# A change to a kernel

A Trainium2 kernel in raw Bass. Each change is traced through the code before it is run; then its result is given, and at the end why.

## The inputs

From the reference program:

~~~python
D_MODEL = 1024
BATCH = 1
SEQ = 256
DEPTH = 2
CHUNK = 64
Q_BLOCK = 128
MEM_LEN = 256
D_MIX = D_MODEL
DIFF_HEADS = 4
DIFF_HEAD_DIM = 64
DIFF_V_DIM = 2 * DIFF_HEAD_DIM
D_DIFF_QK = DIFF_HEADS * 2 * DIFF_HEAD_DIM
D_DIFF = DIFF_HEADS * DIFF_V_DIM
MLSTM_HEADS = 4
MLSTM_HEAD_DIM = 64
D_MLSTM = MLSTM_HEADS * MLSTM_HEAD_DIM
CONV_WIDTH = 4
S5_GROUP = 16
D_S5 = D_MIX - D_DIFF - D_MLSTM
S5_GROUPS = D_S5 // S5_GROUP
S5_STATE = 64
XATTN_HEADS = 4
D_FF = 2816
ROPE_THETA = 10000.0
LN_EPS = 1e-5
DN_ALPHA = (2 * DEPTH) ** 0.25
DN_BETA = (8 * DEPTH) ** -0.25
IN_WIDTHS = (D_DIFF_QK, D_DIFF_QK, D_DIFF,
             D_MLSTM, D_MLSTM, D_MLSTM, D_MLSTM,
             MLSTM_HEADS, MLSTM_HEADS,
             D_S5)
D_IN = sum(IN_WIDTHS)
kernel_name = "hybrid_diffattn_mlstm_s5_streaming_encoder"
~~~

The reference program's inputs, by name, type and shape:

~~~text
x: float32 [1, 256, 1024]
mem: float32 [1, 256, 1024]
ffn_w_gate: float32 [2, 2, 1024, 2816]
ffn_w_up: float32 [2, 2, 1024, 2816]
ffn_w_down: float32 [2, 2, 2816, 1024]
ln_g: float32 [2, 4, 1024]
ln_b: float32 [2, 4, 1024]
w_in: float32 [2, 1024, 2824]
conv_w: float32 [2, 4, 512]
conv_b: float32 [2, 512]
mlstm_gate_b: float32 [2, 8]
mlstm_norm_g: float32 [2, 256]
diff_lambda: float32 [2, 4, 64]
diff_norm_g: float32 [2, 128]
s5_a_re: float32 [2, 16, 64]
s5_a_im: float32 [2, 16, 64]
s5_log_step: float32 [2, 16]
s5_b_re: float32 [2, 16, 64, 16]
s5_b_im: float32 [2, 16, 64, 16]
s5_c_re: float32 [2, 16, 16, 64]
s5_c_im: float32 [2, 16, 16, 64]
s5_d: float32 [2, 256]
s5_glu_w: float32 [2, 256, 256]
s5_glu_b: float32 [2, 256]
w_out: float32 [2, 1024, 1024]
xattn_wq: float32 [2, 1024, 1024]
xattn_wkv: float32 [2, 1024, 2048]
xattn_wo: float32 [2, 1024, 1024]
~~~

## The kernel

This version passes the check below. Parts that the changes do not touch are left out, as marked.

~~~python
import math
from contextlib import ExitStack
import numpy as np
import concourse.bass as bass
from concourse import mybir
F32 = mybir.dt.float32
F32R = mybir.dt.float32r
I32 = mybir.dt.int32
ACT = mybir.ActivationFunctionType
ALU = mybir.AluOpType
AX = mybir.AxisListType.X
D = 1024
SEQ = 256
DEPTH = 2
FF = 2816
P = 128
KC = D // P
TT = SEQ // P
# ... lines 19 to 33 left out
        ("mid", 0): [(0, "K", 2), (0, "K", 3), (0, "V", 0), (0, "V", 1)],
        ("xattn", 0): [(0, "V", 2), (0, "V", 3)],
        ("ffn2", 0): [(1, "K", 0), (1, "K", 1)],
        ("next", 0): [(1, "K", 2), (1, "K", 3)],
        ("mix", 1): [(1, "V", 0), (1, "V", 1)],
        ("mid", 1): [],
        ("xattn", 1): [(1, "V", 2), (1, "V", 3)],
        ("ffn2", 1): [],
        ("next", 1): []}
def unit_order():
    order = []
    for l in range(DEPTH):
        order += [(l, "F0", i) for i in range(FFN_UNITS)]
        order += FILL["mix", l]
        order += [(l, "DV", 0), (l, "DV", 1), (l, "DQ", 0), (l, "DK", 0), (l, "SU", 0), (l, "MQ", 0), (l, "MK", 0),
                  (l, "DQ", 1), (l, "DK", 1), (l, "MM", 0), (l, "MM", 1)]
        mid = FILL["mid", l]
        order += mid[0:3] + [(l, "W", i) for i in range(4)] + mid[3:4] + [(l, "W", 4)]
        order += FILL["xattn", l]
        order += [(l, "WQ", i) for i in range(4)]
        order += [(l, "WO", i) for i in range(5)]
        order += FILL["ffn2", l]
        order += [(l, "F1", i) for i in range(FFN_UNITS)]
        order += FILL["next", l]
    return order
ORDER = unit_order()
UNIT = {key: u for u, key in enumerate(ORDER)}
KV_ORDER = {key: n for n, key in enumerate(k for k in ORDER if k[1] in ("K", "V"))}
# ... lines 62 to 68 stand in the diff
P_C, P_BT, P_DL, P_B = P_END, P_END + 512, P_END + 1024, P_END + 1280
P_COLS = P_B + 512
R_RAD, R_PHI, R_PLO, R_FRE, R_FIM, R_NLAM, R_LRE, R_LIM, R_END = 0, 8, 16, 24, 32, 40, 41, 49, 57
MAGIC = 12582912.0
MAGIC12 = 3072.0
TWO_PI = 6.2831850
DVE_LINKS, POOL_LINKS = 122, 44
def build(nc, x_in, mem_in, wg, wu, wd, ln_g, ln_b, w_in, w_out, wq, wkv, wo, par, const, out):
    wg_v = wg.rearrange("l s (c p) f -> (l s) p c f", p=P)
    wu_v = wu.rearrange("l s (c p) f -> (l s) p c f", p=P)
    wd_v = wd.rearrange("l s (c p) n -> (l s) c p n", p=P)
    win_v = w_in.rearrange("l (c p) n -> l p c n", p=P)
    wout_v = w_out.rearrange("l (c p) n -> l c p n", p=P)
    wq_v = wq.rearrange("l (c p) n -> l p c n", p=P)
    wkv_v = wkv.rearrange("l (c p) n -> l p c n", p=P)
    wo_v = wo.rearrange("l (c p) n -> l c p n", p=P)
    lng_v = ln_g.rearrange("l n d -> (l n) d")
    lnb_v = ln_b.rearrange("l n d -> (l n) d")
    ctx = ExitStack()
    with ctx:
        top = [(nc.sbuf_base + 31) // 32 * 32]
        def place(name, shape, dt, at=None):
            size = 4 * int(np.prod(shape[1:]))
            if at is None:
                at = top[0]
                top[0] += (size + 31) // 32 * 32
            return nc.alloc_sbuf_tensor_at(name, shape, dt, offset=at), at
        def sb(name, shape, dt=F32, at=None):
            return place(name, shape, dt, at)[0]
        kst = sb("kst", [P, K_END])
        X = sb("X", [P, TT, D])
        XH, xh_at = place("XH", [P, KC, SEQ], F32R)
        XL, xl_at = place("XL", [P, KC, SEQ], F32R)
# ... lines 102 to 108 left out
        F8, f8_at = place("F8", [P, 2048], F32)
        KT, kt_at = place("KT", [P, KC, SEQ], F32)
        V, v_at = place("V", [P, TT, D], F32)
        CH, ch_at = place("CH", [P, KC, SEQ], F32R)
        CL, cl_at = place("CL", [P, KC, SEQ], F32R)
        RQ, rq_at = place("RQ", [P, 2048], F32)
        DV, dv_at = place("DV", [P, TT, HEADS, P], F32)
        VA, va_at = place("VA", [P, TT, HEADS, 65], F32)
        SIGO, sigo_at = place("SIGO", [P, TT, 256], F32)
        CATA, cata_at = place("CATA", [P, TT, 512], F32)
        COUT, cout_at = place("COUT", [P, 4, SEQ], F32)
        UT = sb("UT", [P, 2, SEQ])
        PAR = sb("PAR", [P, P_END])
        PCB = sb("PCB", [P, 1024], F32, dv_at)
        PDL = sb("PDL", [P, 256], F32, sigo_at)
        iota = sb("IOTA", [P, STEPS], F32, sigo_at + 1024)
        CUR = sb("CUR", [P, R_END])
        GWH = sb("GWH", [P, KC, 8], F32R)
        GWL = sb("GWL", [P, KC, 8], F32R)
        KM = sb("KM", [P, TILES, P], F32, va_at)
        SM = sb("SM", [P, 224])
        ones_c = sb("ones_c", [P, 1])
        half_c = sb("half_c", [P, 8])
        HB = sb("HB", [P, TT, FB], F32, f8_at)
        SG = sb("SG", [P, TT, FB], F32, f8_at + 2048)
        HH = sb("HH", [P, 2, SEQ], F32R, f8_at + 4096)
        HL = sb("HL", [P, 2, SEQ], F32R, f8_at + 6144)
# ... lines 136 to 141 stand in the diff
        MEMX = sb("MEMX", [P, TT, D], F32, kt_at)
        DQT = sb("DQT", [P, 2, 2, SEQ], F32, rq_at)
        DKT = [sb("DKT0", [P, 2, 2, SEQ], F32, rq_at + 4096), sb("DKT1", [P, 2, 2, SEQ], F32, ch_at)]
        SDA = sb("SDA", [P, HEADS, 384], F32, xh_at)
        ZB = sb("ZB", [P, TT, 256], F32, xl_at)
        AQ = sb("AQ", [P, 4, P], F32, xl_at + 2048)
        DG = PAR[:, P_DG:P_DG + P]
        XP = sb("XP", [P, 2, 2, 256], F32, f8_at)
        XPT = sb("XPT", [P, 2, 2, 256], F32, f8_at + 4096)
        ZW = sb("ZW", [P, 2, 2, SEQ], F32, gb_at)
        ZT = sb("ZT", [P, 2, SEQ], F32, gb_at + 4096)
        ZS = sb("ZS", [P, 2, SEQ], F32, gb_at + 6144)
        ZG = sb("ZG", [P, 2, SEQ], F32, gb_at)
        TRIG = sb("TRIG", [P, 2, TILES, STEPS], F32, ch_at)
        EC, ESN = TRIG[:, 0], TRIG[:, 1]
        RADT = sb("RADT", [P, TILES, STEPS], F32, ch_at + 4096)
        CQ = sb("CQ", [P, 2, TILES, TAPS + 1, 32], F32, ch_at + 6144)
        assert cl_at == ch_at + 8192 and cout_at == cata_at + 4096
        EF = sb("EF", [P, TILES, STEPS], F32, rq_at)
        EW = sb("EW", [P, 256], F32, v_at + 6144)
        LB = sb("LB", [P, TAPS - 1, 512], F32, rq_at + 2048)
        PB = sb("PB", [P, TILES, 2, P], F32, cata_at)
        SW = sb("SW", [P, 512], F32, v_at)
        XG = sb("XG", [P, TT, D], F32, f8_at)
        HH2 = sb("HH2", [P, 2, SEQ], F32R, rq_at + 2048)
        HL2 = sb("HL2", [P, 2, SEQ], F32R, rq_at + 4096)
        RV = sb("RV", [HEADS, 2, SEQ], F32, v_at + 2048)
# ... lines 169 to 174 left out
        PS = ctx.enter_context(nc.psum_tensor("PS", [P, 8, 512], F32))
        Y = PS[:, 0:4, :].rearrange("p b n -> p (b n)").rearrange("p (t n) -> p t n", t=TT)
        def bank(b):
            return PS[:, b, :]
        ident = kst[:, K_ID:K_ID + P]
        tri = kst[:, K_TRI:K_TRI + P]
        cmask = kst[:, K_CM:K_CM + CHUNK].unsqueeze(1).to_broadcast([P, 2, CHUNK])
# ... lines 182 to 185 left out
        class Event:
            def __init__(self, name, per, first=0):
                self.sem, self.per, self.first = ctx.enter_context(nc.semaphore(name)), per, first
            def at(self, l, n):
                return l * self.per + (self.first + n)
# ... lines 191 to 195 left out
        const_rest = Event("const_rest", 0)
# ... lines 197 to 235 left out
        km_copied = Event("km_copied", 2)
        km_ready = Event("km_ready", 1)
        km_used = Event("km_used", 1)
        k_zero = Event("k_zero", 2)
        pad_zero = Event("pad_zero", 0)
        u4_low = Event("u4_low", 1)
        u4_high = Event("u4_high", 1)
        g4_low = Event("g4_low", 1)
        g4_high = Event("g4_high", 1)
        km_zero = Event("km_zero", 1)
        va_ones = Event("va_ones", 1)
        conv_first = Event("conv_first", 4)
        half_set = Event("half_set", 0)
        gw_hi = Event("gw_hi", 1)
        gw_lo = Event("gw_lo", 1)
        ut_ready = Event("ut_ready", 1)
        gate_done = Event("gate_done", 1)
        gate_tok = Event("gate_tok", 1)
        gateT_done = Event("gateT_done", 1)
        gate_read = Event("gate_read", 1)
        gate_abs = Event("gate_abs", 1)
        gate_log = Event("gate_log", 1)
        rows_ready = Event("rows_ready", 1)
        cols_done = Event("cols_done", 1)
        cols_read = Event("cols_read", 1)
        mbc_done = Event("mbc_done", 2)
        dv_read = Event("dv_read", TT)
        mm_read = Event("mm_read", TT)
# ... lines 264 to 270 stand in the diff
        bu_read = Event("bu_read", 2)
        state_ready = Event("state_ready", 2)
        state_used = Event("state_used", 2)
        gelu_done = Event("gelu_done", 1)
        glu_done = Event("glu_done", 1)
        glu_sig = Event("glu_sig", 1)
        c_hi_in = Event("c_hi_in", 1)
        c_hi = Event("c_hi", 1)
        c_lo = Event("c_lo", 1)
        kv_read = Event("kv_read", 0)
        decay_done = Event("decay_done", HEADS)
        ms_done = Event("ms_done", HEADS)
        msd_ready = Event("msd_ready", HEADS)
        num_done = Event("num_done", TT)
        num_read = Event("num_read", 1)
        den_part = Event("den_part", 5)
        ds_done = Event("ds_done", HEADS)
        ds_max = Event("ds_max", HEADS)
        dp_done = Event("dp_done", HEADS)
        daT_done = Event("daT_done", HEADS)
        daT_read = Event("daT_read", HEADS)
        do_done = Event("do_done", HEADS)
        dp_scale = Event("dp_scale", HEADS)
        dp_mixed = Event("dp_mixed", HEADS)
        do_read = Event("do_read", HEADS)
        ml_var = Event("ml_var", 1)
        ml_root = Event("ml_root", 1)
        a_var = Event("a_var", 2)
# ... lines 299 to 327 left out
        def _(sp):
# ... lines 329 to 386 left out
            for l in range(DEPTH):
# ... lines 388 to 392 left out
                load_cols(UNIT[l, "DK", 0], win_v, l, C_DK)
                load_cols(UNIT[l, "SU", 0], win_v, l, C_SU)
# ... lines 395 to 397 left out
                load_cols(UNIT[l, "DK", 1], win_v, l, C_DK + 256)
# ... lines 399 to 423 left out
        def _(pe):
# ... lines 425 to 431 left out
            def gate_up_tile(u, half, t, c0=0, c1=4):
# ... lines 433 to 435 left out
                for c in range(c0, c1):
                    k = 4 * half + c
                    mm = prod(bank(4 + t), XH[:, k, tok], XL[:, k, tok], wh[:, c, :], wl[:, c, :],
# ... lines 439 to 453 left out
            def rows_tile(u, chunks, ah, al, t, first, last):
# ... lines 455 to 458 left out
                for i, c in enumerate(chunks):
                    for half in range(2):
                        cols = slice(512 * half, 512 * half + 512)
                        mm = prod(bank(2 * t + half), ah[:, c, tok], al[:, c, tok], wh[:, i, cols], wl[:, i, cols],
                                  first and i == 0, last and i == n - 1)
                return mm
            def rows_half(u, chunks, ah, al, t, half, last):
# ... lines 466 to 470 left out
                for i, c in enumerate(chunks):
                    mm = prod(bank(2 * t + half), ah[:, c, tok], al[:, c, tok], wh[:, i, cols], wl[:, i, cols],
# ... lines 473 to 499 left out
            def ffn(l, s):
                b = UNIT[l, f"F{s}", 0]
                n = 3 * s
                if l == 0 and s == 0:
# ... lines 504 to 508 left out
                    for c in range(2):
                        nc.tensor.matmul(bank(4), XH[:, c, 0:P], wh[:, c, :], start=(c == 0), stop=False)
                        nc.tensor.matmul(bank(4), XL[:, c, 0:P], wh[:, c, :], start=False, stop=False)
                    pe.wait_ge(first_lo.sem, 1)
                    for c in range(2):
                        nc.tensor.matmul(bank(4), XH[:, c, 0:P], wl[:, c, :], start=False, stop=False)
# ... lines 515 to 526 left out
                if bare:
# ... lines 528 to 531 left out
                    for c in range(4):
                        nc.tensor.matmul(bank(5), XH[:, c, P:SEQ], wh[:, c, :], start=(c == 0), stop=False)
                        nc.tensor.matmul(bank(5), XH[:, c, P:SEQ], wl[:, c, :], start=False, stop=False)
                    pe.wait_ge(xT_lo.sem, xT_lo.at(l, 4 * n + 3))
                    for c in range(4):
                        mm = nc.tensor.matmul(bank(5), XL[:, c, P:SEQ], wh[:, c, :], start=False, stop=False)
# ... lines 538 to 599 left out
            def memory_unit(key, b, between=None):
                u = UNIT[key]
                if key[1] == "K":
                    form_b(u, b, MH, ML)
# ... lines 604 to 635 left out
            def form_b(u, b, mh, ml):
                unit_ready(u)
                form_b_half(u, b, mh, ml, 0)
                form_b_half(u, b, mh, ml, 1).then_inc(unit_used.sem, 1)
            def first_query(l):
# ... lines 641 to 644 left out
                for half in range(2):
                    cs = range(4 * half, 4 * half + 4)
                    pe.wait_ge(xT_hi.sem, xT_hi.at(l, 4 * 2 + 2 + half + 1))
                    for c in cs:
                        for f in range(2):
                            o, cols = PS[:, 4, f * SEQ:f * SEQ + SEQ], slice(f * P, f * P + P)
                            nc.tensor.matmul(o, wh[:, c, cols], XH[:, c, :], start=(c == 0 and f == 0), stop=False,
                                             skip_group_check=True)
                            nc.tensor.matmul(o, wl[:, c, cols], XH[:, c, :], start=False, stop=False,
                                             skip_group_check=True)
                    pe.wait_ge(xT_lo.sem, xT_lo.at(l, 4 * 2 + 2 + half + 1))
                    for c in cs:
                        for f in range(2):
                            o, cols = PS[:, 4, f * SEQ:f * SEQ + SEQ], slice(f * P, f * P + P)
                            mm = nc.tensor.matmul(o, wh[:, c, cols], XL[:, c, :], start=False, stop=(c == KC - 1),
                                                  skip_group_check=True)
                mm.then_inc(unit_used.sem, 1)
            def form_a_tile(u, half, b, ah, al, t):
# ... lines 663 to 665 left out
                for c in range(4):
                    k = 4 * half + c
                    mm = prod(bank(b + t), ah[:, k, tok], al[:, k, tok], wh[:, c, :], wl[:, c, :],
# ... lines 669 to 683 left out
            def s5_taps(l, f):
# ... lines 685 to 689 left out
                for j in range(BANDS):
                    i = 4 * f + j
                    for part in range(2):
                        o = 512 + part * 256 + i * 32
                        mm = nc.tensor.matmul(PS[0:32, 7, j * P:j * P + P], PCB[:, o:o + 32],
                                              CQ[:, part, i, 0:TAPS, :].rearrange("p a c -> p (a c)"),
                                              start=(part == 0), stop=(part == 1))
                mm.then_inc(km_done.sem, 1)
            def s5_in(l):
                pe.wait_ge(u4_low.sem, u4_low.at(l, 1))
                pe.wait_ge(u4_high.sem, u4_high.at(l, 1))
                for i in range(TILES):
                    for part in range(2):
                        o = part * 256 + (i % 4) * STEPS
                        mm = nc.tensor.matmul(PS[:, 4 + i // 4, o:o + STEPS], PB[:, i, part, :], U4[:, i, :],
# ... lines 705 to 713 left out
            def s5_out(l, b):
# ... lines 715 to 717 left out
                for i in range(4 * b, 4 * b + 4):
                    o = i * STEPS
                    for part in range(2):
                        mm = nc.tensor.matmul(PS[:, 2, o + 1:o + STEPS],
                                              CQ[:, part, i, 1:TAPS + 1, :].rearrange("p a c -> p (a c)"),
                                              ZW[:, b, part, (i % 4) * STEPS:(i % 4) * STEPS + STEPS - 1],
                                              start=False, stop=True, skip_group_check=True)
                mm.then_inc(state_used.sem, 1)
            def mlstm_scores(l, h):
                if h == 0:
                    pe.wait_ge(silu_done.sem, silu_done.at(l, 1))
                if h < 2:
                    pe.wait_ge(decay_done.sem, decay_done.at(l, 2 * h + 2))
                else:
                    pe.wait_ge(msd_ready.sem, msd_ready.at(l, h - 1))
                b = h % 2
                k = COUT[:, 2 + h // 2, :]
                q = QP[:, h // 2, h % 2, :]
                nc.tensor.matmul(PS[:, b, 0:256], k[:, 0:P], q[:, :], start=True, stop=True)
                nc.tensor.matmul(PS[:, b, 256:384], k[:, P:SEQ], q[:, P:SEQ], start=True, stop=True)\
                    .then_inc(ms_done.sem, 1)
            def mlstm_num(l):
                pe.wait_ge(msd_ready.sem, msd_ready.at(l, HEADS))
                for t in range(TT):
                    for h in range(HEADS):
                        o = PS[:, 2 + t, h * 65:h * 65 + 65]
                        if t == 0:
                            mm = nc.tensor.matmul(o, SDA[:, h, 0:P], VA[:, 0, h, :], start=True, stop=True)
                        else:
# ... lines 747 to 764 stand in the diff
                between()
                form_b_half(u, b, XH, XL, 1).then_inc(unit_used.sem, 1)
            def head_bank(h):
                return 4 if h == 2 else 6
            def diff_scores(l, h):
                b = head_bank(h)
                u = h // 2
                pe.wait_ge(roped.sem, roped.at(l, 2 * u + 2))
                if h == 1 or h == 3:
                    pe.wait_ge(do_read.sem, do_read.at(l, h // 2 + 1))
                for t in (0, 1):
                    k1 = P * (t + 1)
                    o = PS[:, b + 1 - t, 0:2 * k1].rearrange("p (m n) -> p m n", m=2)
                    nc.tensor.matmul(o, DQT[:, u, h % 2, t * P:t * P + P], DKT[u][:, h % 2, :, 0:k1], start=True, stop=False,
                                     skip_group_check=True)
                    mm = nc.tensor.matmul(o[:, :, k1 - CHUNK:k1], ident, cmask, start=False, stop=True,
                                          skip_group_check=True)
                mm.then_inc(ds_done.sem, 1)
            def diff_turn(l, h):
                b = head_bank(h)
                pe.wait_ge(dp_mixed.sem, dp_mixed.at(l, h + 1))
                for i in range(3):
                    mm = nc.tensor.transpose(PS[:, b, i * P:i * P + P], PR[:, 0, i * P:i * P + P], ident)
                mm.then_inc(daT_done.sem, 1)
            def diff_out(l, h):
                b = head_bank(h)
                pe.wait_ge(daT_read.sem, daT_read.at(l, h + 1))
                o = PS[:, b + 1, :]
                nc.tensor.matmul(o[:, 0:P], AT[:, 0:P], DV[:, 0, h, :], start=True, stop=True)
                nc.tensor.matmul(o[:, P:2 * P], AT[:, P:2 * P], DV[:, 0, h, :], start=True, stop=False)
                nc.tensor.matmul(o[:, P:2 * P], AT[:, 2 * P:3 * P], DV[:, 1, h, :], start=False, stop=True)\
                    .then_inc(do_done.sem, 1)
            def turn_cat(l, src, c0, b):
                for cc in range(2):
                    for t in range(TT):
                        c = c0 + cc
                        mm = nc.tensor.transpose(PS[:, b, cc * SEQ + t * P:cc * SEQ + t * P + P],
                                                 src[:, t, c * P:c * P + P], ident)
# ... lines 803 to 809 stand in the diff
                                                 (R_IN, R_NEG)[r][:, t * P:t * P + P], ident[0:4, 0:4])
                mm.then_inc(cols_done.sem, 1)
            def spread(l):
                pe.wait_ge(cols_read.sem, cols_read.at(l, 1))
                for i in range(2):
                    for hh in range(2):
                        h = 2 * i + hh
                        pick = ident[:, h:h + 1].to_broadcast([P, P])
                        nc.tensor.matmul(PS[:, i, hh * SEQ:hh * SEQ + SEQ], pick, GATES[:, :], start=True, stop=False,
                                         skip_group_check=True)
                        nc.tensor.matmul(PS[:, i, hh * SEQ:hh * SEQ + P], ident, tri, start=False, stop=True,
                                         skip_group_check=True)
                        nc.tensor.matmul(PS[:, 3, h * P:h * P + P], pick, GATES[:, P:SEQ], start=True, stop=False)
                        mm = nc.tensor.matmul(PS[:, 3, h * P:h * P + P], ident, tri, start=False, stop=True)
                    mm.then_inc(mbc_done.sem, 1)
            def mid(l, i, b):
                if i < len(FILL["mid", l]):
                    memory_unit(FILL["mid", l][i], b)
            def mix(l):
                pe.wait_ge(km_copied.sem, km_copied.at(l, 2))
                fill_around("mix", l, l, 1)
                turned(l, 1, 0)
                dv = UNIT[l, "DV", 0]
                unit_ready(dv)
                form_a_tile(dv, 0, 0, XH, XL, 0)
                turn_x(l, 1, 1)
                unit_ready(dv + 1)
                form_a_tile(dv + 1, 1, 0, XH, XL, 0)
                turned(l, 1, 1)
# ... lines 839 to 853 stand in the diff
                    mm = nc.tensor.matmul(PS[0:4, 3, g * SEQ:g * SEQ + SEQ], ident[:, 4 * g:4 * g + 4],
                                          GATES[:, :], start=True, stop=True)
# ... lines 856 to 875 stand in the diff
                form_a_tile(UNIT[l, "MM", 1], 1, 0, XH, XL, 0)
                cols(l)
                pe.wait_ge(g4_low.sem, g4_low.at(l, 1))
                pe.wait_ge(g4_high.sem, g4_high.at(l, 1))
                for f in range(2):
                    for c in range(2):
                        o = P_GLU + c * 256 + f * P
                        mm = nc.tensor.matmul(PS[:, 2, f * SEQ:f * SEQ + SEQ], PAR[:, o:o + P], UT[:, c, :],
                                              start=(c == 0), stop=(c == 1))
                mm.then_inc(glu_done.sem, 1)
                form_a_tile(UNIT[l, "MM", 1], 1, 0, XH, XL, 1).then_inc(unit_used.sem, 1)
                diff_turn(l, 1)
                diff_scores(l, 2)
                pe.wait_ge(glu_sig.sem, glu_sig.at(l, 1))
                mid(l, 0, 2)
                pe.wait_ge(mm_read.sem, mm_read.at(l, TT))
                spread(l)
                diff_out(l, 1)
                diff_turn(l, 2)
                mlstm_scores(l, 0)
                if FILL["mid", l]:
                    pe.wait_ge(decay_done.sem, decay_done.at(l, HEADS))
                    mid(l, 1, 3)
                mlstm_scores(l, 1)
                diff_out(l, 2)
                diff_scores(l, 3)
                mlstm_scores(l, 2)
                mlstm_scores(l, 3)
# ... lines 904 to 949 left out
                for i in range(2):
                    for half in range(2):
                        n = slice(512 * half, 512 * half + 512)
                        nc.tensor.matmul(bank(half), CH[:, 2 + i, 0:P], wh[:, i, n], start=False, stop=False)
                        nc.tensor.matmul(bank(half), CH[:, 2 + i, 0:P], wl[:, i, n], start=False, stop=False)
                pe.wait_ge(cat_lo.sem, cat_lo.at(l, 3))
                for i in range(2):
                    for half in range(2):
                        n = slice(512 * half, 512 * half + 512)
                        mm = nc.tensor.matmul(bank(half), CL[:, 2 + i, 0:P], wh[:, i, n], start=False, stop=(i == 1))
                mm.then_inc(y_half.sem, 1)
                rows_tile(w, [2, 3], CH, CL, 1, False, True).then_inc(unit_used.sem, 1)
            def xattn(l):
# ... lines 963 to 995 left out
                for i in range(4):
                    if i > 0:
                        form_b(UNIT[l, "WQ", i], 4 + i, XH, XL)
# ... lines 999 to 1037 left out
        def _(act):
# ... lines 1039 to 1052 left out
            def turned_half(l, n, t, half):
                act.wait_ge(xT_psum.sem, xT_psum.at(l, 4 * n + 2 * t + half + 1))
                copy(XH[:, 4 * half:4 * half + 4, t * P:t * P + P],
# ... lines 1056 to 1118 left out
                silu(0)
                act.wait_ge(unit_used.sem, 3 * j + UNIT[l, f"F{s}", 0] + 4)
                silu(1)
            def evac(l, event, n, dst, src, done, wait_used=None):
                if wait_used is None:
                    act.wait_ge(event.sem, event.at(l, n))
                else:
                    act.wait_ge(unit_used.sem, UNIT[wait_used] + 1)
                return copy(dst, src).then_inc(done.sem, 1)
            def kv_out(key, b):
                i = key[2]
                dst = KT[:, 2 * i:2 * i + 2, :] if key[1] == "K" else V[:, :, 256 * i:256 * i + 256]
                evac(0, None, 0, dst, PS[:, b, :].rearrange("p (f n) -> p f n", f=2), kv_read, key)
            def fill_out(where, l, i):
                if i < len(FILL[where, l]):
                    kv_out(FILL[where, l][i], (7, 3)[i])
            def taps_out(l, f):
                act.wait_ge(km_done.sem, km_done.at(l, f + 1))
                act.wait_ge(km_zero.sem, km_zero.at(l, 1))
                for tap in range(TAPS):
                    r = slice(32 * tap, 32 * tap + 32)
                    k = copy(KM[r, 4 * f:4 * f + 4, 32 * tap:P],
                             PS[0:32, 7, :].rearrange("p (j n) -> p j n", j=BANDS)[:, :, 0:P - 32 * tap])
                k.then_inc(km_copied.sem, 1)
            def head_bank(h):
                return 4 if h == 2 else 6
            def swap_copy(l, i):
                b = (6, 7, 4, 5)[i]
# ... lines 1147 to 1155 stand in the diff
                if half == 0:
                    act.wait_ge(bu_done.sem, bu_done.at(l, 2))
                for f in range(2 * half, 2 * half + 2):
                    w = P_CW + 4 * f + 3
                    nc.scalar.activation(COUT[:, f, :], PS[:, half, (f % 2) * SEQ:(f % 2) * SEQ + SEQ], ACT.Identity,
                                         bias=PAR[:, P_CB + f:P_CB + f + 1], scale=PAR[:, w:w + 1])\
                        .then_inc(conv_first.sem, 1)
            def decay(l, i):
                act.wait_ge(mbc_done.sem, mbc_done.at(l, 2))
                for h in range(2 * i, 2 * i + 2):
                    nc.scalar.activation(SDA[:, h, 0:SEQ], PS[:, i, (h % 2) * SEQ:(h % 2) * SEQ + SEQ], ACT.Exp, scale=-1.0,
                                         bias=SM[:, 184 + h:185 + h])
                    nc.scalar.activation(SDA[:, h, SEQ:384], PS[:, 3, h * P:h * P + P], ACT.Exp, scale=-1.0,
                                         bias=SM[:, 188 + h:189 + h]).then_inc(decay_done.sem, 1)
            def diff_exp(l, h):
                b = head_bank(h)
                act.wait_ge(ds_max.sem, ds_max.at(l, h + 1))
                if h >= 1:
                    act.wait_ge(daT_done.sem, daT_done.at(l, h))
                for m in range(2):
                    for t, (x, y) in enumerate(((0, P), (P, 384))):
                        k = 8 + 4 * (h % 2) + 2 * t + m
                        q = 48 + 4 * (h % 2) + 2 * m + t
                        o = m * (P + P * t)
                        e = nc.scalar.activation(PR[:, m, x:y], PS[:, b + 1 - t, o:o + P + P * t], ACT.Exp, scale=0.125,
                                                 bias=SM[:, k:k + 1], accum_out=SM[:, q:q + 1])
                e.then_inc(dp_done.sem, 1)
            def diff_turned(l, h):
# ... lines 1184 to 1236 left out
            def mix(l):
                split()
                split()
                for t in range(TT):
                    evac(l, None, 0, DV[:, t, :, :], bank(t).rearrange("p (h d) -> p h d", h=HEADS), dv_read, (l, "DV", 1))
# ... lines 1242 to 1246 left out
                evac(l, None, 0, UT[:, :, :].rearrange("p f (s k) -> p f k s", s=TAPS),
                     PS[:, 2, :].rearrange("p (f k s) -> p f k s", f=2, s=TAPS), ut_ready, (l, "SU", 0))
# ... lines 1249 to 1270 left out
                act.wait_ge(state_used.sem, state_used.at(l, 2))
# ... lines 1272 to 1378 left out
            act.dma_start(ident, const[:, K_ID:K_ID + P]).then_inc(const_in.sem, 16)
# ... lines 1380 to 1401 left out
        def _(dve):
# ... lines 1403 to 1460 left out
            def turned_half(l, n, t, half):
                dve.wait_ge(xT_hi.sem, xT_hi.at(l, 4 * n + 2 * t + half + 1))
                cs = slice(4 * half, 4 * half + 4)
                low(XL[:, cs, t * P:t * P + P], PS[:, 4 + 2 * t + half, :].rearrange("p (c n) -> p c n", c=4),
                    XH[:, cs, t * P:t * P + P]).then_inc(xT_lo.sem, 1)
# ... lines 1466 to 1583 left out
                dve.wait_ge(hT_hi.sem, hT_hi.at(l, 11 * s + BLOCKS))
                low(HL2[:, :, :], PS[:, 6, :].rearrange("p (c n) -> p c n", c=2), HH2[:, :, :]).then_inc(hT_lo.sem, 1)
                split()
            def tables(l, stage):
                if stage == 0:
                    dve.wait_ge(rest_in.sem, rest_in.at(l, 48))
                    dve.wait_ge(lam_ready.sem, lam_ready.at(l, 1))
                    v.tensor_copy(RADT[:, :, :], CUR[:, R_RAD:R_RAD + 8].unsqueeze(2).to_broadcast([P, TILES, STEPS]))
                    each = iota[:, :].unsqueeze(1).to_broadcast([P, TILES, STEPS])
                    v.tensor_tensor(ESN[:, :, :], each, CUR[:, R_PHI:R_PHI + 8].unsqueeze(2).to_broadcast([P, TILES, STEPS]), ALU.mult)
                    link(v.tensor_tensor(EC[:, :, :], each, CUR[:, R_PLO:R_PLO + 8].unsqueeze(2).to_broadcast([P, TILES, STEPS]), ALU.mult))
                    v.memset(RADT[:, :, 0:1], 0.0)
                    link(v.tensor_scalar(EF[:, :, :], ESN[:, :, :], MAGIC, MAGIC, ALU.add, ALU.subtract))
                if stage == 1:
                    link(v.tensor_tensor(ESN[:, :, :], ESN[:, :, :], EF[:, :, :], ALU.subtract))
                    link(v.tensor_tensor(ESN[:, :, :], ESN[:, :, :], EC[:, :, :], ALU.add))
                    link(v.tensor_scalar(EC[:, :, :], ESN[:, :, :], 0.25, None, ALU.add))
                if stage == 2:
                    link(v.tensor_scalar(EF[:, :, :], EC[:, :, :], MAGIC, MAGIC, ALU.add, ALU.subtract))
                    link(v.tensor_tensor(EC[:, :, :], EC[:, :, :], EF[:, :, :], ALU.subtract))
                    link(v.tensor_scalar(EF[:, :, :], ESN[:, :, :], MAGIC, MAGIC, ALU.add, ALU.subtract))
                    v.tensor_tensor(ESN[:, :, :], ESN[:, :, :], EF[:, :, :], ALU.subtract).then_inc(phase_ready.sem, 1)
            def skip_taps(l):
                dve.wait_ge(km_copied.sem, km_copied.at(l, 2))
                for i in range(TILES):
                    ins = v.scalar_tensor_tensor(KM[:, i, :], ident, PAR[:, P_D + i:P_D + i + 1], KM[:, i, :],
                                                 ALU.mult, ALU.add)
# ... lines 1611 to 1617 stand in the diff
                if i == 0:
                    dve.wait_ge(const_rest.sem, 16)
                else:
                    dve.wait_ge(roped.sem, roped.at(l, i))
# ... lines 1622 to 1629 stand in the diff
                else:
                    dve.wait_ge(k_zero.sem, k_zero.at(l, u + 1))
                    for m in range(2):
                        r = 64 * m
                        ins = v.tensor_tensor(DKT[u][r:r + 64, :, m, :], ZT[r:r + 64, :, :], ZS[r:r + 64, :, :], ALU.add)
                ins.then_inc(roped.sem, 1)
            def s5_states(l, b):
                dve.wait_ge(bu_done.sem, bu_done.at(l, b + 1))
                if b == 0:
                    dve.wait_ge(table_ready.sem, table_ready.at(l, 1))
                    dve.wait_ge(roped.sem, roped.at(l, 2))
                else:
                    dve.wait_ge(state_ready.sem, state_ready.at(l, 1))
                both = PS[:, 4 + b, :].rearrange("p (c n) -> p c n", c=2)
                z = ZW[:, b]
                cos = EC[:, 4 * b:4 * b + 4, :].rearrange("p f k -> p (f k)").unsqueeze(1).to_broadcast([P, 2, SEQ])
                sin = ESN[:, 4 * b:4 * b + 4, :].rearrange("p f k -> p (f k)").unsqueeze(1).to_broadcast([P, 2, SEQ])
                rad = RADT[:, 4 * b:4 * b + 4, :].rearrange("p f k -> p (f k)")
                v.tensor_tensor(z, both, cos, ALU.mult)
                v.tensor_tensor(ZT[:, :, :], both, sin, ALU.mult).then_inc(bu_read.sem, 1)
                dve.wait_ge(bu_read.sem, bu_read.at(l, b + 1))
                v.tensor_tensor(z[:, 0, :], z[:, 0, :], ZT[:, 1, :], ALU.add)
                link(v.tensor_tensor(z[:, 1, :], z[:, 1, :], ZT[:, 0, :], ALU.subtract))
                for part in range(2):
                    ins = v.tensor_tensor_scan(ZS[:, part, :], rad, z[:, part, :], 0.0, ALU.mult, ALU.add)
                link(ins)
                v.tensor_tensor(z, ZS[:, :, :], cos, ALU.mult)
                link(v.tensor_tensor(ZT[:, :, :], ZS[:, :, :], sin, ALU.mult))
# ... lines 1658 to 1671 left out
            def gates_in(l):
# ... lines 1673 to 1675 left out
                v.tensor_scalar(R_NEG, R_LOG, -1.0, None, ALU.mult).then_inc(gate_read.sem, 1)
                dve.wait_ge(gate_read.sem, gate_read.at(l, 1))
# ... lines 1678 to 1918 left out
            def prepare_phase(l):
# ... lines 1920 to 1924 left out
                for part in (6.28125, 0.0019350051879882812, 3.0199159819e-7):
                    link(v.scalar_tensor_tensor(th, ph, -part, th, ALU.mult, ALU.add))
# ... lines 1927 to 1952 left out
            def prepare_last(l):
# ... lines 1954 to 1971 left out
                dve.wait_ge(const_rest.sem, 16)
                li = kst[:, K_LAM:K_LAM + 2 * DEPTH].rearrange("p (a l) -> p l a", a=2)
# ... lines 1974 to 2004 left out
        def _(pool):
# ... lines 2006 to 2017 left out
            def scale_c(l):
# ... lines 2019 to 2030 left out
                lb = [LB[:, k, :].rearrange("p (part i c) -> p part i c", part=2, i=TILES) for k in range(TAPS - 1)]
# ... lines 2032 to 2044 left out
                cr, cn = ([CQ[:, part, :, tap, :] for tap in range(TAPS + 1)] for part in range(2))
# ... lines 2046 to 2092 left out
            pool.dma_start(kst[:, P:K_END], const[:, P:K_END]).then_inc(const_rest.sem, 16)
            pool.wait_ge(raw_loaded[4].sem, 64)
            for l in range(DEPTH):
# ... lines 2096 to 2105 left out
                g.memset(DKT[0][:, :, :, :], 0.0).then_inc(k_zero.sem, 1)
                pool.wait_ge(state_ready.sem, state_ready.at(l, 2))
                g.memset(DKT[1][:, :, :, :], 0.0).then_inc(k_zero.sem, 1)
                root_a(l, 0)
                pool.wait_ge(state_used.sem, state_used.at(l, 2))
                pool.wait_ge(roped.sem, roped.at(l, 4))
                pool.wait_ge(c_hi_in.sem, c_hi_in.at(l, 1))
                load_gb(l, 1)
                root_ml(l)
                root_a(l, 1)
                root(l, 1)
                pool.wait_ge(x_ready.sem, x_ready.at(l, 4))
                load_gb(l, 2)
                if l + 1 < DEPTH:
                    load_params(l + 1)
                root(l, 2)
                pool.wait_ge(x_ready.sem, x_ready.at(l, 6))
                load_gb(l, 3)
                root(l, 3)
                assert count["n"] == POOL_LINKS, count["n"]
_INS = ["x", "mem", "ffn_w_gate", "ffn_w_up", "ffn_w_down", "ln_g", "ln_b", "w_in", "w_out", "xattn_wq",
        "xattn_wkv", "xattn_wo"]
def constants():
    k = np.zeros((P, K_COLS), np.float32)
    k[:, K_ID:K_ID + P] = np.eye(P)
    q = np.arange(P)
    k[:, K_CM:K_CM + CHUNK] = np.where(q < CHUNK, -1e30, 0.0)[:, None]
# ... lines 2133 to 2139 stand in the diff
    k[:, K_LAM:K_LAM + DEPTH] = LAMBDA_INIT
    k[:, K_LAM + DEPTH:K_LAM + 2 * DEPTH] = [1.0 - v for v in LAMBDA_INIT]
    return k
def lay_out(a):
    p = np.zeros((DEPTH, P, P_COLS), np.float32)
    for l in range(DEPTH):
        for g in range(GROUPS):
            tile, par = g // 2, g % 2
            for part, (b, c) in enumerate((("s5_b_re", "s5_c_re"), ("s5_b_im", "s5_c_im"))):
                row, col = 32 * (tile // 2) + par * 16, P_B + (tile % 2) * 256 + part * P + par * 64
                p[l, row:row + 16, col:col + 64] = a[b][l, g].T
                col = P_C + part * 256 + tile * 32 + par * 16
                p[l, par * 64:par * 64 + 64, col:col + 16] = a[c][l, g].T
                col = P_BT + part * 256 + tile * 32 + par * 16
                p[l, par * 64:par * 64 + 64, col:col + 16] = a[b][l, g]
            for col, name in ((P_ARE, "s5_a_re"), (P_AIM, "s5_a_im"), (P_LST, "s5_log_step")):
                p[l, par * 64:par * 64 + 64, col + tile] = a[name][l, g]
        p[l, :, P_GLU:P_GLU + 512] = a["s5_glu_w"][l].reshape(2, P, 256).transpose(1, 0, 2).reshape(P, 512)
        p[l, :, P_GLUB:P_GLUB + 2] = a["s5_glu_b"][l].reshape(2, P).T
        p[l, :, P_D:P_D + TILES] = np.tile(a["s5_d"][l].reshape(TILES, 32).T, (TAPS, 1))
        p[l, :, P_CW:P_CW + 16] = a["conv_w"][l].reshape(4, 4, P).transpose(2, 1, 0).reshape(P, 16)
        p[l, :, P_CB:P_CB + 4] = a["conv_b"][l].reshape(4, P).T
        p[l, 0:4, P_GB:P_GB + 2] = a["mlstm_gate_b"][l].reshape(2, 4).T
        gw = a["w_in"][l][:, 2560:2568].reshape(KC, P, 8).transpose(1, 0, 2)
        p[l, :, P_GW:P_GW + 64] = gw.reshape(P, 64)
        p[l, :, P_DG:P_DG + P] = a["diff_norm_g"][l][None]
        p[l, :, P_MG:P_MG + 256] = a["mlstm_norm_g"][l][None]
        p[l, :, P_DL:P_DL + 256] = a["diff_lambda"][l].reshape(1, 256)
    return p
def kernel(**inputs):
    import concourse.bacc as bacc
    from concourse.bass_utils import run_bass_kernel_spmd
    a = {k: np.asarray(v) for k, v in inputs.items()}
    arrays = {n: np.ascontiguousarray(a[n]) for n in _INS}
# ... lines 2174 to 2181 left out
~~~

## The check

Each version is built for the chip and then run in the instruction-level simulator with its race detector on. The run must end, and the outputs must be finite and agree with the reference within bounds. A version can fail by a data race, a semaphore race, a deadlock, NaN or inf, wrong values, a read of memory that it has not written, or a refusal by the build. The simulator fills memory that was never written with NaN and refuses most reads of bytes that still belong to an earlier tile. The race detector takes semaphore waits and drains, with what follows from them, as order. Queue order serves between TensorE's matmuls and transposes, except in the row-tile case below; on another engine it does not order a compute instruction's write after an earlier compute instruction's read, whatever the distance. It also counts as data races, when nothing orders them, two engines on one PSUM bank and 32-partition quadrant, reads included; two matmuls from different row tiles of one tiling mode into one bank and quadrant; and two Pool instructions in which different Q7 cores both read or both write the same 16 partitions, the cores being counted from each operand's start partition. A wait on an engine's compute instruction covers its earlier compute instructions. Most reads of SBUF or PSUM bytes last written under another tensor's name are refused, padding included.

## Change 1, to the kernel above

~~~diff
--- before.py
+++ after.py
@@ -62,7 +62,7 @@
 EARLY = {(0, l): 2 for l in range(DEPTH)} | {(1, l): 2 for l in range(DEPTH)} | {(2, 0): 3, (2, 1): 1, (3, 0): 3, (3, 1): 0}
 HALF = {UNIT[l, w, i] for l in range(DEPTH) for w in ("W", "WO") for i in range(2)}
 C_DQ, C_DK, C_DV, C_MQ, C_MK, C_MV, C_SU = 0, 512, 1024, 1536, 1792, 2048, 2568
-K_ID, K_CM, K_TRI, K_SWAP, K_COS, K_SIN, K_LAM, K_END = 0, 128, 192, 320, 448, 704, 960, 964
+K_ID, K_CM, K_TRI, K_COS, K_SIN, K_LAM, K_END = 0, 128, 192, 320, 576, 832, 836
 K_IOTA, K_COLS = K_END, K_END + STEPS
 P_GLU, P_GLUB, P_D, P_CW, P_CB, P_GB, P_GW, P_DG, P_MG, P_ARE, P_AIM, P_LST, P_END = (
     0, 512, 514, 522, 538, 542, 544, 608, 736, 992, 1000, 1008, 1016)
@@ -136,6 +136,7 @@
         PR = sb("PR", [P, 2, 384], F32, f8_at)
         AT = sb("AT", [P, 384], F32, f8_at + 3072)
         XE = sb("XE", [P, 2, SEQ], F32, f8_at)
+        XS = sb("XS", [P, 2, SEQ], F32, sigo_at)
         CATM = sb("CATM", [P, TT, 256], F32, f8_at + 6144)
         U4 = sb("U4", [P, TILES, STEPS], F32, f8_at + 6144)
         QX = sb("QX", [P, KC, SEQ], F32, rq_at)
@@ -264,7 +265,7 @@
         conv_done = Event("conv_done", 4)
         silu_done = Event("silu_done", 1)
         swap_in = Event("swap_in", 4)
-        swap_done = Event("swap_done", 4)
+        swap_moved = Event("swap_moved", 4 * 64)
         rope_part = Event("rope_part", 4)
         roped = Event("roped", 4)
         bu_done = Event("bu_done", 2)
@@ -747,18 +748,6 @@
                             nc.tensor.matmul(o, SDA[:, h, P:2 * P], VA[:, 0, h, :], start=True, stop=False)
                             mm = nc.tensor.matmul(o, SDA[:, h, 2 * P:3 * P], VA[:, 1, h, :], start=False, stop=True)
                     mm.then_inc(num_done.sem, 1)
-            def swap_halves(l, i):
-                b = (0, 1, 3, 3)[i]
-                pe.wait_ge(swap_in.sem, swap_in.at(l, i + 1))
-                if i == 0:
-                    pe.wait_ge(const_rest.sem, 16)
-                    pe.wait_ge(dv_read.sem, dv_read.at(l, TT))
-                if i == 2:
-                    pe.wait_ge(gate_read.sem, gate_read.at(l, 1))
-                if i == 3:
-                    pe.wait_ge(roped.sem, roped.at(l, 3))
-                nc.tensor.matmul(bank(b), kst[:, K_SWAP:K_SWAP + P], XE[:, :, :].rearrange("p h n -> p (h n)"),
-                                 start=True, stop=True).then_inc(swap_done.sem, 1)
             def form_b_around(u, b, between):
                 unit_ready(u)
                 form_b_half(u, b, XH, XL, 0)
@@ -803,7 +792,7 @@
                 mm.then_inc(catT_done.sem, 1)
             def cols(l):
                 pe.wait_ge(rows_ready.sem, rows_ready.at(l, 1))
-                pe.wait_ge(roped.sem, roped.at(l, 4))
+                pe.wait_ge(gate_read.sem, gate_read.at(l, 1))
                 for r in range(2):
                     for t in range(TT):
                         mm = nc.tensor.transpose(PS[:, 3, r * 8 + t * 4:r * 8 + t * 4 + 4],
@@ -839,15 +828,15 @@
                 form_a_tile(dv, 0, 0, XH, XL, 1).then_inc(unit_used.sem, 1)
                 form_a_tile(dv + 1, 1, 0, XH, XL, 1).then_inc(unit_used.sem, 1)
                 form_b(UNIT[l, "DQ", 0], 6, XH, XL)
-                form_b_around(UNIT[l, "DK", 0], 7, lambda: swap_halves(l, 0))
-                form_b_around(UNIT[l, "SU", 0], 2, lambda: swap_halves(l, 1))
+                form_b(UNIT[l, "DK", 0], 7, XH, XL)
+                form_b(UNIT[l, "SU", 0], 2, XH, XL)
                 fill_read("mix", l, 1)
                 pe.wait_ge(gw_lo.sem, gw_lo.at(l, 1))
                 for c in range(KC):
                     mm = prod(PS[0:8, 3, 0:SEQ], GWH[:, c, :], GWL[:, c, :], XH[:, c, :], XL[:, c, :],
                               c == 0, c == KC - 1)
                 mm.then_inc(gate_done.sem, 1)
-                pe.wait_ge(roped.sem, roped.at(l, 1))
+                pe.wait_ge(dv_read.sem, dv_read.at(l, TT))
                 form_b_around(UNIT[l, "MQ", 0], 0, lambda: s5_in(l))
                 pe.wait_ge(gate_tok.sem, gate_tok.at(l, 1))
                 for g in range(2):
@@ -856,20 +845,18 @@
                 mm.then_inc(gateT_done.sem, 1)
                 diff_scores(l, 0)
                 s5_local(l)
-                pe.wait_ge(roped.sem, roped.at(l, 2))
                 form_b(UNIT[l, "MK", 0], 1, XH, XL)
                 pe.wait_ge(bu_read.sem, bu_read.at(l, 1))
                 form_b(UNIT[l, "DQ", 1], 4, XH, XL)
                 diff_turn(l, 0)
                 s5_out(l, 0)
                 pe.wait_ge(bu_read.sem, bu_read.at(l, 2))
-                form_b_around(UNIT[l, "DK", 1], 5, lambda: swap_halves(l, 2))
+                form_b(UNIT[l, "DK", 1], 5, XH, XL)
                 diff_out(l, 0)
                 s5_out(l, 1)
                 pe.wait_ge(conv_done.sem, conv_done.at(l, 4))
                 unit_ready(UNIT[l, "MM", 0])
                 form_a_tile(UNIT[l, "MM", 0], 0, 0, XH, XL, 0)
-                swap_halves(l, 3)
                 form_a_tile(UNIT[l, "MM", 0], 0, 0, XH, XL, 1).then_inc(unit_used.sem, 1)
                 diff_scores(l, 1)
                 unit_ready(UNIT[l, "MM", 1])
@@ -1147,9 +1134,14 @@
                 act.wait_ge(unit_used.sem, UNIT[l, ("DQ", "DK")[i % 2], i // 2] + 1)
                 if i == 2:
                     act.wait_ge(daT_done.sem, daT_done.at(l, 1))
-                if i % 2 == 1:
-                    act.wait_ge(swap_done.sem, swap_done.at(l, i))
+                if i > 0:
+                    act.wait_ge(swap_moved.sem, swap_moved.at(l, 64 * i))
+                    act.wait_ge(rope_part.sem, rope_part.at(l, i))
                 copy(XE[:, :, :], PS[:, b, :].rearrange("p (h n) -> p h n", h=2)).then_inc(swap_in.sem, 1)
+                act.wait_ge(swap_in.sem, swap_in.at(l, i + 1))
+                for q in range(4):
+                    r, w = 32 * q, 32 * (q ^ 1)
+                    act.dma_start(XS[w:w + 32, :, :], XE[r:r + 32, :, :]).then_inc(swap_moved.sem, 16)
             def conv_tap(l, half):
                 key = (l, ("MQ", "MK")[half], 0)
                 act.wait_ge(unit_used.sem, UNIT[key] + 1)
@@ -1611,7 +1603,7 @@
                 ins.then_inc(km_ready.sem, 1)
             def rope(l, i):
                 u, part = i // 2, i % 2
-                b, c = ((6, 0), (7, 1), (4, 3), (5, 3))[i]
+                b = (6, 7, 4, 5)[i]
                 dve.wait_ge(swap_in.sem, swap_in.at(l, i + 1))
                 if i == 2:
                     dve.wait_ge(state_ready.sem, state_ready.at(l, 2))
@@ -1622,8 +1614,8 @@
                 cos = kst[:, K_COS:K_COS + SEQ].unsqueeze(1).to_broadcast([P, 2, SEQ])
                 sin = kst[:, K_SIN:K_SIN + SEQ].unsqueeze(1).to_broadcast([P, 2, SEQ])
                 v.tensor_tensor(ZT[:, :, :], PS[:, b, :].rearrange("p (h n) -> p h n", h=2), cos, ALU.mult)
-                dve.wait_ge(swap_done.sem, swap_done.at(l, i + 1))
-                v.tensor_tensor(ZS[:, :, :], PS[:, c, :].rearrange("p (h n) -> p h n", h=2), sin, ALU.mult)                    .then_inc(rope_part.sem, 1)
+                dve.wait_ge(swap_moved.sem, swap_moved.at(l, 64 * (i + 1)))
+                v.tensor_tensor(ZS[:, :, :], XS[:, :, :], sin, ALU.mult).then_inc(rope_part.sem, 1)
                 dve.wait_ge(rope_part.sem, rope_part.at(l, i + 1))
                 if part == 0:
                     ins = v.tensor_tensor(DQT[:, u, :, :], ZT[:, :, :], ZS[:, :, :], ALU.add)
@@ -2133,7 +2125,6 @@
     k[:, K_TRI:K_TRI + P] = np.where(q[:, None] > q[None, :], 1e30, 0.0)
     inv = np.float32(10000.0) ** (-np.arange(0, 64, 2, dtype=np.float32) / np.float32(64))
     ang = np.arange(SEQ, dtype=np.float32)[:, None] * inv[None, :].astype(np.float32)
-    k[:, K_SWAP:K_SWAP + P] = np.eye(P)[q ^ 32]
     k[:, K_COS:K_COS + SEQ] = np.tile(np.cos(ang).T, (4, 1))
     k[:, K_SIN:K_SIN + SEQ] = np.tile(np.concatenate([-np.sin(ang).T, np.sin(ang).T]), (2, 1))
     k[:, K_IOTA:K_IOTA + STEPS] = np.arange(STEPS)
~~~

### Trace

1. Hunks in order.
 - Constants: K_SWAP goes; K_COS=320, K_SIN=576, K_LAM=832, K_END=836.
 - New XS, [P,2,256] F32, at sigo_at.
 - Event swap_done becomes swap_moved, 256 per layer.
 - PE swap_halves is deleted, with its waits on swap_in, const_rest, dv_read, gate_read and roped(3), and its writes to banks 0, 1, 3, 3.
 - cols waits gate_read(1) in place of roped(4).
 - In mix, DK0, SU and DK1 become plain form_b, MQ waits dv_read(TT) in place of roped(1), roped(2) before MK goes, and swap_halves(3) goes.
 - ACT swap_copy gets waits on swap_moved and rope_part for i>0, then swap_in and four DMAs.
 - DVE rope reads XS instead of PSUM bank c.
 - constants() drops the swap matrix.

2. Column layout: K_TRI 192+128=320, COS 320+256=576, SIN 832, LAM 832+4=836. No column overlaps. K_IOTA follows K_END in both the slice names and constants(). The printed uses go by name. Closed.

3. Does the exchange give the same values? The old product gave out[m]=XE[m^32]. The new loop has q=0: r=0, w=32; q=1: r=32, w=0; q=2: r=64, w=96; q=3: r=96, w=64. These are the same pairs, and all 128 partitions of XS are written. Each DMA takes its partitions from dim 0 (32 rows), with 512 floats per row, and both sides are F32 in SBUF. The DMA page of the Trainium skill ties casts, accumulation and transposes to particular issuers; this copy is none of these, so ACT may issue it. The `tensor_tensor` operands XS, sin and ZS start at partition 0.

4. Semaphore counts. Four DMAs of 16 give 64 per i. Layer 0: i=0 reaches 64, i=1 128, i=3 256. Layer 1 starts at 256, and DVE waits for 256+64(i+1). Could a partial count from a later batch satisfy a wait? Batch i+1 is issued only after `act.wait_ge(swap_moved.sem, swap_moved.at(l, 64 * i))`. For the step between layers, DVE waited 256 in rope(3) of layer 0, and diff_scores(2) needs roped(4) before that layer can continue. Every wait asks for the whole total issued so far, so shared completion is sound.

5. XE hazards inside the swaps. The copy on ACT is read by a DMA; the added `act.wait_ge(swap_in.sem, swap_in.at(l, i + 1))` orders it. The next copy overwrites XE after swap_moved(64*i), so the DMA reads are finished. The next DMAs overwrite XS after rope_part(i), which DVE raises on the very instruction that reads XS. For i=1: waits 64 and 1. For i=3: waits 192 and 3. All close.

6. Does XE meet PR? Both are at f8_at. diff_exp(0) follows ds_max(1), from diff_scores(0), which waits roped(2), and that follows swap_moved(128). Closed. swap_copy(2) still waits daT_done(1). The last batch is tighter: diff_exp(1) writes PR after ds_max(2), while formerly PE ran swap_halves(3) ahead of diff_scores(1). Now diff_scores(1) waits only roped(2) and do_read(1). If DVE executes rope(3) before the head-1 maximum, its wait for 256 closes the DMA reads. The DVE mix order is left out; the old PE order, swap 3 and then scores 1, is consistent with rope(3) first but does not prove it.

7. XS bytes: 2048 at sigo_at, exactly SIGO, and also PDL (first 1024) and IOTA (from 1024). Reads of IOTA stand in tables stage 0, ahead of phase_ready. Could XS land before them? The sine work that consumes phase_ready, and DVE's prepare calls, are at left-out places. `PCB` shares `DV`'s bytes in the same way, so the reads of `PCB` have to end before `mix` evacuates `DV`. That does not settle the PDL read. No printed line shows an IOTA or PDL read after swap_copy(0). The reload in load_params(1) comes after x_ready(l,4), well past rope.

8. SIGO after XS: its ACT write follows MM work. Removing roped(4) from cols takes away one proof that rope(3) had read XS. The old code shows conv_done(4) came before PE swap 3, hence before rope(3) finished, so conv_done does not supply the order. If ACT runs diff_exp(1) or a later step before SIGO, ds_max(2) supplies it under the order of step 6. The ACT lines are left out, so this stays unproved either way.

9. Banks 0 and 1. DV tiles are read by ACT; MQ writes bank 0 after dv_read(TT), and MK writes bank 1 later. The old rope reads of these banks no longer exist. MM tile 0 follows conv_done(4), as before. Closed.

10. Bank 3. The gate rows and their transpose are written by PE, and gate_read comes from DVE. The removed swap 2 relied on the same gate_read before overwriting the bank, and cols now waits it too. No rope reads bank 3 any more. Closed.

11. Banks 4 to 7. DQ0/DK0 in 6/7 are read by DVE and ACT. diff_scores(0) waits roped(2), which covers rope's reads and, through swap_in, ACT's. Head 2 in 4/5 waits roped(4). DQ1 and DK1 keep bu_read(1) and bu_read(2).

12. const_rest: PE formerly waited it directly. cmask is now first read in diff_scores(0), whose roped(2) descends from DVE's `dve.wait_ge(const_rest.sem, 16)` at i=0. tri in spread comes later on PE. The order is transitive and holds. ident has its own load.

13. Deadlock? ACT at i=1 needs rope_part(1), which needs only swap_in(1), const_rest and the DMAs. At i=2 it needs rope_part(2). At i=3 ACT needs rope(2), which needs state_ready(2), roped(2), swap_in(3) and swap_moved(192); none of these needs swap_copy(3). A cycle would require DVE to wait, before rope(2), on ACT work placed after swap_copy(3). MK's conv input is formed before DK1 on PE, which suggests conv_tap comes earlier. PE itself sheds waits and cannot form a new cycle.

14. Weighing: values, counts, legality and banks close. The riskiest new accesses are the last XS and XE uses, against SIGO and PR. The lines that should close them are DVE's `dve.wait_ge(swap_moved.sem, swap_moved.at(l, 64 * (i + 1)))` and the later ds_max event. No printed line shows a failure; the forecast is a pass, with an SBUF data race as the main alternative.

Verdict before the run: it passes the check (chance of passing: 66 in 100).

### Result

The version read memory that it had not written, or went out of bounds.

~~~text
RuntimeError: Attempt to read data for sbuf tensor KM_90 (id: 47) accessed memory that's potentially conflicting with
  - XS_101 (line 95, 
~~~

## Trying a fix

The message, cut after "line 95", says that a read of `KM_90` met bytes held by `XS_101`. `VA` takes 2 * 4 * 65 * 4 = 2080 bytes, a multiple of 32, so `sigo_at` is `va_at + 2080`. `KM` also starts at `va_at` and takes 8 * 128 * 4 = 4096 bytes, so it covers the first 2016 bytes of `SIGO`. The change's line placing `XS` at `sigo_at` sends the swapped halves over the S5 tap matrices, which `mix` had ready through `km_ready` and which `s5_local` likely reads after the first swaps. Step 7 overlooked `KM`. One safe choice for `XS` is 2048 bytes that stay free from swap 0 to rope 3. No printed gap suffices whole: `f8_at + 4608` to `f8_at + 6144` lies between `AT` and `U4`, and the last 1024 bytes of `V` lie behind `EW`. Two halves fit there.

~~~diff
--- before.py
+++ after.py
@@ -137,5 +137,5 @@
         AT = sb("AT", [P, 384], F32, f8_at + 3072)
         XE = sb("XE", [P, 2, SEQ], F32, f8_at)
-        XS = sb("XS", [P, 2, SEQ], F32, sigo_at)
+        XS = [sb("XS0", [P, SEQ], F32, f8_at + 4608), sb("XS1", [P, SEQ], F32, v_at + 7168)]
         CATM = sb("CATM", [P, TT, 256], F32, f8_at + 6144)
         U4 = sb("U4", [P, TILES, STEPS], F32, f8_at + 6144)
@@ -266,5 +266,5 @@
         silu_done = Event("silu_done", 1)
         swap_in = Event("swap_in", 4)
-        swap_moved = Event("swap_moved", 4 * 64)
+        swap_moved = Event("swap_moved", 4 * 128)
         rope_part = Event("rope_part", 4)
         roped = Event("roped", 4)
@@ -1136,5 +1136,5 @@
                     act.wait_ge(daT_done.sem, daT_done.at(l, 1))
                 if i > 0:
-                    act.wait_ge(swap_moved.sem, swap_moved.at(l, 64 * i))
+                    act.wait_ge(swap_moved.sem, swap_moved.at(l, 128 * i))
                     act.wait_ge(rope_part.sem, rope_part.at(l, i))
                 copy(XE[:, :, :], PS[:, b, :].rearrange("p (h n) -> p h n", h=2)).then_inc(swap_in.sem, 1)
@@ -1142,5 +1142,6 @@
                 for q in range(4):
                     r, w = 32 * q, 32 * (q ^ 1)
-                    act.dma_start(XS[w:w + 32, :, :], XE[r:r + 32, :, :]).then_inc(swap_moved.sem, 16)
+                    for m in range(2):
+                        act.dma_start(XS[m][w:w + 32, :], XE[r:r + 32, m, :]).then_inc(swap_moved.sem, 16)
             def conv_tap(l, half):
                 key = (l, ("MQ", "MK")[half], 0)
@@ -1163,4 +1164,6 @@
                 b = head_bank(h)
                 act.wait_ge(ds_max.sem, ds_max.at(l, h + 1))
+                if h == 1:
+                    act.wait_ge(swap_moved.sem, swap_moved.at(l, 512))
                 if h >= 1:
                     act.wait_ge(daT_done.sem, daT_done.at(l, h))
@@ -1613,8 +1616,10 @@
                     dve.wait_ge(roped.sem, roped.at(l, i))
                 cos = kst[:, K_COS:K_COS + SEQ].unsqueeze(1).to_broadcast([P, 2, SEQ])
-                sin = kst[:, K_SIN:K_SIN + SEQ].unsqueeze(1).to_broadcast([P, 2, SEQ])
+                sin = kst[:, K_SIN:K_SIN + SEQ]
                 v.tensor_tensor(ZT[:, :, :], PS[:, b, :].rearrange("p (h n) -> p h n", h=2), cos, ALU.mult)
-                dve.wait_ge(swap_moved.sem, swap_moved.at(l, 64 * (i + 1)))
-                v.tensor_tensor(ZS[:, :, :], XS[:, :, :], sin, ALU.mult).then_inc(rope_part.sem, 1)
+                dve.wait_ge(swap_moved.sem, swap_moved.at(l, 128 * (i + 1)))
+                for m in range(2):
+                    ins = v.tensor_tensor(ZS[:, m, :], XS[m][:, :], sin, ALU.mult)
+                ins.then_inc(rope_part.sem, 1)
                 dve.wait_ge(rope_part.sem, rope_part.at(l, i + 1))
                 if part == 0:
~~~

Neither half of `XS` now meets `KM`, `AT`, `PR`, `U4`, `EW`, `RV` or the V units filled during `mix`. Eight DMAs of 16 give 128 per swap and 512 per layer, and every wait follows that count. The added wait in `diff_exp` also closes the last read of `XE` before `PR` overwrites it. Tensors placed on left-out lines might use the same gaps, and a hidden ACT or DVE order could still race or deadlock; a pass is more likely. Chance of passing: 73 in 100.

The patched version failed with a data race.

~~~text
RaceCondition: Single-core race (core 0)
WRITE(XS1_102) without proper synchronization with prior op WRITE(GATES_131) which is Pool instruction #68, but this WRITE is only synchronized with Pool instructions through #67. The current op is SDMA packets on HWDGE queue of Activation (qActDynamicHW) engines 0,1,2,3,4,5,6,7,8,9,10,11,12,13,14,15 (#2 on engine 0).
Prior Instruction I-11087 :  PL Memset out=[dt.float32@GATES_131_set:[[256, 128], [1, 256]]] mode=Const constant=0 
Current Instruction I-7951 : ACT DMACopy out=[dt.float32@XS1_102_set+8192:[[256, 32], [1, 256]]] in=[dt.float32@XE_100_set+256:[[512, 32], [1, 256]]] queue=qActDynamicHW mode=Copy oob_is_err=True cce_op=AluOpType.bypass single_packet=False ant_dge_precooked=False  update:S[swap_moved]+=16
~~~

### A second try, on top of the first

`XS` no longer lies over `KM`, but the patch fell short: its second half landed on a tensor placed on a left-out line. The message names a Pool memset of `GATES_131`, 256 floats on 128 partitions, which is instruction #68, while the DMA into `XS1_102` is ordered only behind Pool's #67. `XS1` starts at `v_at + 7168`, so `GATES` overlaps the last 1024 bytes of `V`. A wait would not do, since `spread` reads `GATES` after all four swaps. The second half needs other bytes. Those from `f8_at + 2048` to `f8_at + 3072` belong to `PR`, as `XE` below them does, and `PR` is idle at the swaps by the same waits. They end where `AT` begins. `diff_exp` for head 1 must then also wait for the last read of `XS1`, by rope 3.

~~~diff
--- before.py
+++ after.py
@@ -137,5 +137,5 @@
         AT = sb("AT", [P, 384], F32, f8_at + 3072)
         XE = sb("XE", [P, 2, SEQ], F32, f8_at)
-        XS = [sb("XS0", [P, SEQ], F32, f8_at + 4608), sb("XS1", [P, SEQ], F32, v_at + 7168)]
+        XS = [sb("XS0", [P, SEQ], F32, f8_at + 4608), sb("XS1", [P, SEQ], F32, f8_at + 2048)]
         CATM = sb("CATM", [P, TT, 256], F32, f8_at + 6144)
         U4 = sb("U4", [P, TILES, STEPS], F32, f8_at + 6144)
@@ -1165,5 +1165,5 @@
                 act.wait_ge(ds_max.sem, ds_max.at(l, h + 1))
                 if h == 1:
-                    act.wait_ge(swap_moved.sem, swap_moved.at(l, 512))
+                    act.wait_ge(rope_part.sem, rope_part.at(l, 4))
                 if h >= 1:
                     act.wait_ge(daT_done.sem, daT_done.at(l, h))
~~~

`XS1` now shares the lifetime of `XE`: swaps 0 and 1 precede the first write of `PR`, swap 2 waits `daT_done(1)`, and `rope_part(4)` covers both the DMA reads of `XE` and the last read of `XS1`. `GATES` is left alone. The risks are a DVE order that puts rope 3 behind head 1's mixing, which would deadlock, and an earlier user of these F8 bytes on a left-out line. Neither seems likely, so a pass is favoured. Chance of passing: 76 in 100.

The patched version passed the check.

The run confirms the patched version in the simulator; it was not run on a chip. The patch cures the fault and keeps the DMA exchange. It gives up the single buffer: eight copies and two sine multiplies per swap, and one more wait before head 1's exponentials. No run tested that wait alone. The first try guessed that no left-out tensor used its gaps. `PR` is idle at swap 3 because `swap_copy(2)` waits `daT_done(1)` and head 1's exponentials wait for `rope_part(4)`. An ACT order with `diff_exp(1)` before `swap_copy(3)` would have deadlocked, and the run ended.

## Why change 1 failed

The deciding rule is in the check: most reads of SBUF or PSUM bytes last written under another tensor's name are refused, and this read of `KM` was one. Before the change the swapped halves went to PSUM banks, so the exchange wrote none of the SBUF bytes that hold the taps in `KM`.

The first try met a second rule. A DMA that writes bytes written earlier by another engine needs waits that order it behind that write, and nothing ordered it behind Pool's memset.

A chip would be harmed: by the placements and the message, part of the S5 taps in `KM` is overwritten with query or key values and then read. Not run on a chip.

The trace in hindsight. Step 7 went wrong: "XS bytes: 2048 at sigo_at, exactly SIGO, and also PDL (first 1024) and IOTA (from 1024)." It listed only names whose placement mentions `sigo_at`, assuming that a tensor placed elsewhere ends before it. No step visited `KM`, though its placement is printed and `P_D` to `P_CW` (514 to 522) gives its 8 tiles.

Step 14 repeated the gap by naming only `SIGO` and `PR` as neighbours. Its "No printed line shows a failure" passed over the placements of `VA`, `SIGO` and `KM`, which show the overlap.

Step 8 left the order of the last `XS` read and the `SIGO` write open. The patched version has no part of `XS` in `SIGO`, so that question is gone. Step 6 left the order of the last `XE` read and the `PR` write to DVE's order; the patched version states it with a wait on `rope_part`. The values in step 3, the counts in step 4 and the banks in steps 9 to 11 hold.

To carry over. When a new buffer is placed over an existing address, compute the byte range of every tensor placed below it as well, and check which of them are live, instead of matching only names that share its base.
